# A change to a kernel

A Trainium2 kernel in Tile. Each change is traced through the code before it is run; then its result is given, and at the end why.

## The inputs

From the reference program:

~~~python
D_MODEL = 1024
BATCH = 1
SEQ = 512
DEPTH = 2
GRID_W = 64
CTX_LEN = 256
EPS = 1e-6
NEG_INF = -1e30
ROPE_THETA = 10000.0
Q_BLOCK = 128
DA_HEADS = 4
DA_HEAD_DIM = 64
DA_QK_WIDTH = DA_HEADS * 2 * DA_HEAD_DIM
DA_V_WIDTH = DA_HEADS * 2 * DA_HEAD_DIM
ROPE_AXIS = DA_HEAD_DIM // 2
ROPE_HALF = ROPE_AXIS // 2
SG_CHUNK = 128
SG_GROUPS = 4
SG_WIDTH = 512
SG_GROUP_DIM = SG_WIDTH // SG_GROUPS
NA_HEADS = 8
NA_HEAD_DIM = 64
NA_WIDTH = NA_HEADS * NA_HEAD_DIM
NA_ROWS_MAX = 8
NA_COLS = 16
N_BRANCH = 3
BRANCH_WIDTH = 512
OFF_KA = 0
OFF_VA = OFF_KA + DA_QK_WIDTH
OFF_KC = OFF_VA + DA_V_WIDTH
OFF_VC = OFF_KC + NA_WIDTH
KV_COLS = OFF_VC + NA_WIDTH
OFF_QA = KV_COLS
OFF_QC = OFF_QA + DA_QK_WIDTH
OFF_ZB = OFF_QC + NA_WIDTH
OFF_GATE = OFF_ZB + 2 * SG_WIDTH
IN_COLS = OFF_GATE + N_BRANCH * D_MODEL
N_GROUPS = 4
EXPERTS_PER_GROUP = 8
N_EXPERTS = N_GROUPS * EXPERTS_PER_GROUP
TOP_K = 2
D_EXPERT = 512
MOE_BLOCK = 128
~~~

The reference program's inputs, by name, type and shape:

~~~text
x: float32 [1, 512, 1024]
c: float32 [1, 1024]
ctx: float32 [1, 256, 1024]
c_ctx: float32 [1024]
w_ada: float32 [2, 1024, 6144]
b_ada: float32 [2, 6144]
g_norm_mix: float32 [2, 1024]
g_norm_ffn: float32 [2, 1024]
w_in: float32 [2, 1024, 7168]
da_lambda: float32 [2, 4, 64]
da_subln_g: float32 [2, 128]
sg_ln_g: float32 [2, 512]
sg_ln_b: float32 [2, 512]
sg_w: float32 [2, 4, 128, 128]
sg_b: float32 [2, 4, 128]
na_rpb: float32 [2, 8, 15, 31]
w_branch: float32 [2, 3, 512, 1024]
w_out: float32 [2, 1024, 1024]
moe_w_group: float32 [2, 1024, 4]
moe_b_group: float32 [2, 4]
moe_w_router: float32 [2, 1024, 32]
moe_b_router: float32 [2, 32]
moe_w_gate: float32 [2, 32, 1024, 512]
moe_w_up: float32 [2, 32, 1024, 512]
moe_w_down: float32 [2, 32, 512, 1024]
g_final: float32 [1024]
~~~

## The kernel

This version passes the check below. Parts that the changes do not touch are left out, as marked.

~~~python
import math
from contextlib import ExitStack
import numpy as np
import concourse.bass as bass
import concourse.tile as tile
from concourse import mybir
from concourse.bass import ds
from concourse._compat import with_exitstack
F32 = mybir.dt.float32
F32R = mybir.dt.float32r
BF = mybir.dt.bfloat16
I32 = mybir.dt.int32
AF = mybir.ActivationFunctionType
ALU = mybir.AluOpType
AX = mybir.AxisListType
PSUM = bass.MemoryType.PSUM
DRAM = bass.MemoryType.DRAM
D = 1024
KC = 8
TL = 512
TC = 256
T0 = TL + TC
EPS = 1e-6
NEG = -1e30
NE = 32
NOV = (12, 8)
OOB = 1.0e6
SWAP = [i ^ 16 for i in range(32)]
# ... lines 29 to 31 left out
def backbone(ctx: ExitStack, tc: tile.TileContext, a, out, dbg=None):
    nc = tc.nc
    dbg = dbg or {}
    V, S, G, PE, SP = nc.vector, nc.scalar, nc.gpsimd, nc.tensor, nc.sync
    const = ctx.enter_context(tc.tile_pool(name="const", bufs=1))
    big = ctx.enter_context(tc.tile_pool(name="big", bufs=2))
    dram = ctx.enter_context(tc.tile_pool(name="dram", bufs=1, space=DRAM))
    ctx.enter_context(tc.manual_schedule())
    jp = const.tile([128, 128], F32, name="jp")
    G.iota(jp, pattern=[[1, 128]], base=0, channel_multiplier=-1, allow_small_or_imprecise_dtypes=True)
    ident = const.tile([128, 128], F32, name="ident")
    V.tensor_scalar(ident, jp, 0.0, None, op0=ALU.is_equal)
    tri = const.tile([128, 128], BF, name="tri")
    V.tensor_scalar(tri, jp, 0.0, None, op0=ALU.is_gt)
    ones = const.tile([128, 128], F32, name="ones")
    V.memset(ones, 1.0)
    onesb = const.tile([128, 128], BF, name="onesb")
    V.memset(onesb, 1.0)
    epst = const.tile([128, 1], F32, name="epst")
    V.memset(epst, EPS)
    mhalf = const.tile([128, 1], F32, name="mhalf")
    V.memset(mhalf, -0.5)
    pidx = const.tile([128, 1], F32, name="pidx")
    G.iota(pidx, pattern=[[0, 1]], base=0, channel_multiplier=1, allow_small_or_imprecise_dtypes=True)
    io128 = const.tile([128, 128], F32, name="io128")
    G.iota(io128, pattern=[[1, 128]], base=0, channel_multiplier=0, allow_small_or_imprecise_dtypes=True)
    cvec = const.tile([128, KC, 2], F32, name="cvec")
    SP.dma_start(cvec, a["cond"])
    S.activation(cvec, cvec, AF.Silu)
    vecs = const.tile([128, 5, KC], F32, name="vecs")
    SP.dma_start(vecs, a["gvec"])
    bada = const.tile([128, 2, 48], F32, name="bada")
    SP.dma_start(bada, a["b_ada"])
    gsub = const.tile([128, 2], F32, name="gsub")
    SP.dma_start(gsub, a["gsub"])
    lamv = big.tile([128, 2, 4, 64], F32, tag="big", name="lamv")
    SP.dma_start(lamv, a["lam"].rearrange("(o l) f d -> o l f d", o=1).to_broadcast([128, 2, 4, 64]))
    rbias = const.tile([128, 2, 36], F32, name="rbias")
    SP.dma_start(rbias, a["rbias"].rearrange("(o l) e -> o l e", o=1).to_broadcast([128, 2, 36]))
    modT = [const.tile([128, 2, 48], F32, name=f"mod{l}") for l in range(2)]
    nlam = const.tile([128, 2], F32, name="nlam")
    gpost = const.tile([128, 2], F32, name="gpost")
    lt = big.tile([128, 2, 2, 64], F32, tag="big", name="lt")
    ls = const.tile([128, 2, 2], F32, name="ls")
# ... lines 76 to 85 left out
    hnext = dram.tile([128, KC, T0], F32, name="hnext")
    yd = [[dram.tile([128, 4, T0], F32, name=f"yd{l}{i}") for i in range(3)] for l in range(2)]
    sgd = [dram.tile([TL, 512], F32, name=f"sgd{l}") for l in range(2)]
    xs = [dram.tile([(T0, TL)[l], D], F32, name=f"xs{l}") for l in range(2)]
    yb = [dram.tile([2 * (T0, TL)[l], D], F32, name=f"yb{l}") for l in range(2)]
    def split(hi, lo, x):
        S.copy(hi, x)
        V.tensor_sub(lo, x, hi.bitcast(F32))
    def mm3(ps, parts):
        n = len(parts)
        for i, (lh, ll, rh, rl) in enumerate(parts):
            PE.matmul(ps, lh, rh, start=(i == 0), stop=False)
            PE.matmul(ps, lh, rl, start=False, stop=False)
            PE.matmul(ps, ll, rh, start=False, stop=(i == n - 1))
    def mixer(l, hsrc):
        last = l == 1
        TT = TL if last else T0
        NT = TT // 128
        st = ExitStack()
        wp = st.enter_context(tc.tile_pool(name=f"w{l}", bufs=3))
        p1s = ExitStack()
        p1 = p1s.enter_context(tc.tile_pool(name=f"p1{l}", bufs=1))
        pps = ExitStack()
        pp = pps.enter_context(tc.tile_pool(name=f"pp{l}", bufs=1, space=PSUM))
        mod = modT[l]
        mA = p1.tile([128, 2, KC], F32, name="mA")
# ... lines 112 to 126 left out
        raw, ready, at = {}, {}, {"n": 0}
        def wload(i):
            if i < len(seq) and i not in raw:
                k = seq[i]
                src = {"ada": lambda: a["w_ada"][k[1], k[2]], "in": lambda: a["w_in"][l, k[1]],
                       "out": lambda: a["w_out"][l, k[1]]}[k[0]]()
                t = wp.tile([128, KC, 256], F32, tag="wr", name="wr", bufs=2)
                SP.dma_start(t, src)
                raw[i] = t
        def wsplit(i):
            if i < len(seq) and i not in ready:
                t = raw[i]
                if seq[i][0] == "ada":
                    ready[i] = t
                else:
                    h = wp.tile([128, KC, 256], F32R, tag="wh", name="wh", bufs=2)
                    lo = wp.tile([128, KC, 256], F32R, tag="wl", name="wl", bufs=2)
                    split(h, lo, t)
                    ready[i] = (h, lo)
        def unit(*want):
            i = at["n"]
            assert seq[i] == want, (seq[i], want)
            at["n"] += 1
            for j in range(2):
                wload(i + j)
            wsplit(i)
            return ready[i]
        def ahead():
            i = at["n"]
            wsplit(i)
            if i < len(seq) and seq[i][0] != "ada":
                wload(i + 1)
        def ada(al, n, pool, tagp, tagt):
            w = unit("ada", al, n)
            ps = pool.tile([128, 512], F32, tag=tagp, name="adaps", bufs=3)
            for k in range(KC):
                PE.matmul(ps[:2, :256], cvec[:, k, :], w[:, k, :], start=(k == 0), stop=(k == KC - 1))
            row = wp.tile([2, 256], F32, tag="row", name="row", bufs=2)
            S.copy(row, ps[:2, :256])
            pt = pool.tile([128, 512], F32, tag=tagt, name="adat", bufs=1)
            for j in range(2):
                PE.transpose(pt[:, 2 * j:2 * j + 2], row[:, j * 128:(j + 1) * 128], ident[:2, :2])
            for j in range(2):
                ch = 2 * n + j
                V.tensor_scalar_add(modT[al][:, :, ch], pt[:, 2 * j:2 * j + 2], bada[:, al, ch:ch + 1])
        if l == 0:
            for n in range(8):
                ada(0, n, pp, "pj", "tr")
# ... lines 175 to 178 left out
        for i in range(2):
            t = p1.tile([128, 4, T0], F32, tag="v", name="ht", bufs=2)
            (SP, S)[i].dma_start(t, hsrc[:, 4 * i:4 * i + 4, :])
            ht.append(t)
        psl = pp.tile([128, 512], F32, tag="pj", name="nl", bufs=3)
        psc = pp.tile([128, 512], F32, tag="pj", name="nx", bufs=3)
        for k in range(KC):
            sq = p1.tile([128, T0], F32, tag="sc", name="sq", bufs=4)
# ... lines 187 to 189 left out
        rstd = p1.tile([128, T0], F32, tag="sc", name="rstd", bufs=4)
# ... lines 191 to 193 left out
        xh = big.tile([128, KC, T0], F32R, tag="big", name="xh")
        xl = big.tile([128, KC, T0], F32R, tag="big", name="xl")
        for k in range(KC):
            t = p1.tile([128, T0], F32, tag="sc", name="xn", bufs=4)
# ... lines 198 to 202 left out
        cos = p1.tile([128, TL], F32, name="cos")
        SP.dma_start(cos, a["cos"])
        sin = p1.tile([128, TL], F32, name="sin")
        SP.dma_start(sin, a["sin"])
        Q = [p1.tile([128, 2, 2, T0], F32R, name=f"Q{i}") for i in range(2)]
# ... lines 208 to 210 left out
        def proj_w(w, sub, lo, n, tag="pj"):
            ps = pp.tile([128, 512], F32, tag=tag, name="pj", bufs=3)
            wh, wl = w
            c = slice(sub * 128, sub * 128 + 128)
            mm3(ps[:, :n], [(wh[:, k, c], wl[:, k, c], xh[:, k, lo:lo + n], xl[:, k, lo:lo + n]) for k in range(KC)])
            return ps
        def proj_x(w, nt):
            ps = pp.tile([128, 512], F32, tag="pj", name="pjx", bufs=3)
            wh, wl = w
            c = slice(nt * 128, nt * 128 + 128)
            mm3(ps[:, :256], [(xh[:, k, c], xl[:, k, c], wh[:, k, :], wl[:, k, :]) for k in range(KC)])
            return ps
        vv = p1.tile([128, 6, 512], F32, tag="v", name="vv", bufs=2)
# ... lines 224 to 230 left out
        sgw = p1.tile([128, 2, 4, 128], F32, tag="E", name="sgw", bufs=2)
        S.dma_start(sgw, a["sgw"][l])
        sgb = p1.tile([128, 2, 512], F32, tag="E", name="sgb", bufs=2)
        S.dma_start(sgb, a["sgb"][l].rearrange("(o v) n -> o v n", o=1).to_broadcast([128, 2, 512]))
        lng = p1.tile([128, 512], F32, tag="wT", name="lng", bufs=2)
        S.dma_start(lng, a["sgln"][l, 0:1].to_broadcast([128, 512]))
        lnb = p1.tile([128, 512], F32, tag="wT", name="lnb", bufs=2)
        S.dma_start(lnb, a["sgln"][l, 1:2].to_broadcast([128, 512]))
        for nt in range(NT):
            bs = p1.tile([128, 6], F32, tag="sm", name="bs", bufs=8)
            V.bn_stats(bs, vv[:, nt, :])
            mv = p1.tile([128, 4], F32, tag="sm", name="mv", bufs=8)
# ... lines 243 to 253 left out
        uT = p1.tile([128, 4, T0], F32, tag="v", name="uT", bufs=2)
# ... lines 255 to 264 left out
        for n in range(NT):
            var = 0 if n < 4 else 1
            ps = pp.tile([128, 512], F32, tag="pj", name="sgp", bufs=3)
# ... lines 268 to 270 left out
            t = p1.tile([128, 512], F32, tag="sc", name="sgt", bufs=4)
# ... lines 272 to 281 left out
        def proj_v(u, nm):
            if u in (4, 10):
                vs_[nm] = p1.tile([128, 6, 512], F32, tag="v", name=nm, bufs=2)
            v = vs_[nm]
            w = unit("in", u)
            for nt in range(6):
                if nt == 2:
                    ahead()
                ps = proj_x(w, nt)
                S.copy(v[:, nt, (u % 2) * 256:(u % 2 + 1) * 256], ps[:, :256])
                yield
        def rope(ps):
            sh = p1.tile([128, TL], F32, tag="sc", name="sh", bufs=4)
            V.stream_shuffle(sh, ps, SWAP)
            t = p1.tile([128, TL], F32, tag="sc", name="rt", bufs=4)
            V.tensor_mul(t, ps, cos)
            V.tensor_mul(sh, sh, sin)
            V.tensor_add(t, t, sh)
            return t
        def putq(q, m, dst, src_rows, x):
            S.copy(q[src_rows, m, 0, dst], x)
            V.tensor_sub(q[src_rows, m, 1, dst], x, q[src_rows, m, 0, dst].bitcast(F32))
        def pair(u, i, da, res):
            w = unit("in", u)
            K = p1.tile([128, 2, T0], F32R, tag="K", name="K", bufs=2)
# ... lines 307 to 338 left out
        S_pool = {}
        def da_units(h):
            box = {}
            def make(qb):
                lat = qb < 4
                nk = T0 if lat else TC
                k0 = 0 if lat else TL
                nkt = nk // 128
                c = slice(qb * 128, qb * 128 + 128)
                t = {}
                def A():
                    K, q = kqs[h]
                    if qb == 0:
                        box["y"] = p1.tile([128, T0], F32, tag="ych", name="ych", bufs=1)
                    s = S_pool["p"].tile([128, 2, T0], F32, tag="S", name="S", bufs=1)
                    for m in range(2):
                        b = (512, 256)[m] if lat else TC
                        for (o, n) in ((0, b), (b, nk - b)):
                            if n:
                                mm3(s[:, m, o:o + n], [(q[:, m, 0, c], q[:, m, 1, c], K[:, 0, k0 + o:k0 + o + n],
                                                        K[:, 1, k0 + o:k0 + o + n])])
                    sm = t["sm"] = p1.tile([128, 8], F32, tag="sm", name="sm", bufs=8)
                    V.tensor_reduce(sm[:, 0:2], s[:, :, :nk], axis=AX.X, op=ALU.max)
                    V.tensor_scalar_mul(sm[:, 0:2], sm[:, 0:2], -0.125)
                    e = t["e"] = p1.tile([128, 2, T0], F32, tag="E", name="E", bufs=2)
                    for m in range(2):
                        S.activation(e[:, m, :nk], s[:, m, :nk], AF.Exp, bias=sm[:, m:m + 1], scale=0.125,
                                     accum_out=sm[:, 2 + m:3 + m])
                def B():
                    sm, e = t["sm"], t["e"]
                    V.reciprocal(sm[:, 4:6], sm[:, 2:4])
                    V.tensor_mul(sm[:, 5:6], sm[:, 5:6], nlam[:, l:l + 1])
                    V.tensor_scalar_mul(e[:, 1, :nk], e[:, 1, :nk], sm[:, 5:6])
                    V.scalar_tensor_tensor(e[:, 0, :nk], e[:, 0, :nk], sm[:, 4:5], e[:, 1, :nk],
                                           op0=ALU.mult, op1=ALU.add)
                def C():
                    sm, e = t["sm"], t["e"]
                    wT = p1.tile([128, 6, 128], F32, tag="wT", name="wT", bufs=2)
                    for g in range(0, nkt, 3):
                        n = min(3, nkt - g)
                        tr = pp.tile([128, 512], F32, tag="tr", name="tr", bufs=1)
                        for i in range(n):
                            PE.transpose(tr[:, i * 128:(i + 1) * 128], e[:, 0, (g + i) * 128:(g + i + 1) * 128], ident)
                        dst = wT[:, g:g + n, :].rearrange("p a b -> p (a b)")
                        if g:
                            V.tensor_copy(dst, tr[:, :n * 128])
                        else:
                            S.copy(dst, tr[:, :n * 128])
                    o = pp.tile([128, 512], F32, tag="o", name="o", bufs=1)
                    for i in range(nkt):
                        PE.matmul(o[:, :128], wT[:, i, :], vs_["va"][:, k0 // 128 + i, h * 128:(h + 1) * 128],
                                  start=(i == 0), stop=(i == nkt - 1))
                    yo = t["yo"] = p1.tile([128, 128], F32, tag="yo", name="yo", bufs=2)
                    S.activation(yo, o[:, :128], AF.Square, accum_out=sm[:, 6:7])
                    V.tensor_scalar(sm[:, 6:7], sm[:, 6:7], 1.0 / 128, EPS, op0=ALU.mult, op1=ALU.add)
                    G.tensor_tensor(sm[:, 7:8], sm[:, 6:7], mhalf, op=ALU.pow)
                    V.tensor_scalar_mul(yo, o[:, :128], sm[:, 7:8])
                def Dd():
                    tr = pp.tile([128, 512], F32, tag="tr", name="trq", bufs=1)
                    PE.transpose(tr[:, :128], t["yo"], ident)
                    S.activation(box["y"][:, c], tr[:, :128], AF.Copy, scale=gpost[:, l:l + 1])
                    if qb == NT - 1:
                        G.dma_start(yd[l][0][:, h, :TT], box["y"][:, :TT])
                return A, B, C, Dd
            return [make(qb) for qb in range(NT)]
        VT = ((0, 1), (1, 2), (2, 3), (0, 3))
        def na_units(hp):
            box = {}
            def make(m, j):
                h = 2 * hp + m
                r = slice(m * 64, m * 64 + 64)
                vs = slice(h * 64, h * 64 + 64)
                lat = j < 4
                t = {}
                if lat:
                    segs = (((0, 0, 256), (256, 512, 256)), ((0, 128, 256), (256, 512, 256)),
                            ((0, 256, 512),), ((0, 0, 128), (128, 384, 384)))[j]
                    blocks = [(slice(j * 128, j * 128 + 128), segs, VT[j] + (4, 5))]
                else:
                    blocks = [(slice(TL + b * 128, TL + b * 128 + 128), ((256 * b, 512, 256),), (4, 5)) for b in range(2)]
                nb = len(blocks)
                def A():
                    K, q = kqs[4 + hp]
                    if m == 0 and j == 0:
                        box["y"] = p1.tile([128, T0], F32, tag="ych", name="ych", bufs=1)
                    if j == 0:
                        bt = box["b", m] = p1.tile([128, 3, 256], F32, tag="bias", name="bt", bufs=2)
                        S.dma_start(bt, a["nab"][l, h])
                        V.tensor_scalar_mul(bt, bt, 8.0)
                    s = S_pool["p"].tile([128, 512], F32, tag="S", name="S", bufs=3)
                    for c, segs_, _ in blocks:
                        for o_, k_, n in segs_:
                            mm3(s[:, o_:o_ + n], [(q[:, m, 0, c], q[:, m, 1, c], K[:, 0, k_:k_ + n], K[:, 1, k_:k_ + n])])
                    sm = t["sm"] = p1.tile([128, 8], F32, tag="sm", name="sm", bufs=8)
                    if lat:
                        V.tensor_add(s[:, :256], s[:, :256], box["b", m][:, (0, 1, 1, 2)[j], :])
                    sv = s.rearrange("p (b k) -> p b k", b=nb)
                    V.tensor_reduce(sm[:, 0:nb], sv, axis=AX.X, op=ALU.max)
                    V.tensor_scalar_mul(sm[:, 0:nb], sm[:, 0:nb], -0.125)
                    e = t["e"] = p1.tile([128, 512], F32, tag="E", name="En", bufs=2)
                    ev = t["ev"] = e.rearrange("p (b k) -> p b k", b=nb)
                    for b in range(nb):
                        S.activation(ev[:, b], sv[:, b], AF.Exp, bias=sm[:, b:b + 1], scale=0.125,
                                     accum_out=sm[:, 2 + b:3 + b])
                def B():
                    sm, ev = t["sm"], t["ev"]
                    V.reciprocal(sm[:, 4:4 + nb], sm[:, 2:2 + nb])
                    for b in range(nb):
                        V.tensor_scalar_mul(ev[:, b], ev[:, b], sm[:, 4 + b:5 + b])
                def C():
                    e = t["e"]
                    tr = pp.tile([128, 512], F32, tag="tr", name="tr", bufs=1)
                    for i in range(4):
                        PE.transpose(tr[:, i * 128:(i + 1) * 128], e[:, i * 128:(i + 1) * 128], ident)
                    pT = p1.tile([128, 4, 128], F32, tag="wT", name="pT", bufs=2)
                    (S.copy if j % 2 else V.tensor_copy)(pT.rearrange("p a b -> p (a b)"), tr)
                    if j == 0 or j == 4:
                        box["o"] = pp.tile([128, 512], F32, tag="o", name="o", bufs=1)
                    o = box["o"]
                    i = 0
                    for b, (c, _, vts) in enumerate(blocks):
                        dst = o[:64, c] if lat else o[:64, b * 128:(b + 1) * 128]
                        for ii, vt in enumerate(vts):
                            PE.matmul(dst, vs_["vc"][:, vt, vs], pT[:, i, :], start=(ii == 0), stop=(ii == len(vts) - 1))
                            i += 1
                    ych = box["y"]
                    if j == 3:
                        S.copy(ych[r, 0:128].rearrange("p (o c) -> p o c", o=2),
                               o[:64].rearrange("p (o c) -> p o c", o=8)[:, 0:8:7, :])
                        S.copy(ych[r, 128:512], o[:64, 64:448])
                    if j == 4:
                        S.copy(ych[r, TL:], o[:64, :TC])
                def Dd():
                    if m == 1 and j == (3 if last else 4):
                        G.dma_start(yd[l][2][:, hp, :TT], box["y"][:, :TT])
                return A, B, C, Dd
            return [make(m, j) for m in range(2) for j in range(4 if last else 5)]
        vs_ = {}
        kqs = []
        def one(al, n):
            ada(al, n, pp, "pj", "tr")
            ahead()
            yield
        def work(k):
            if k[0] == "ada":
                return one(k[1], k[2])
            u = k[1]
            if u in (4, 5):
                return proj_v(u, "va")
            if u in (10, 11):
                return proj_v(u, "vc")
            return pair(u, u - 6, True, kqs) if u < 10 else pair(u, u - 8, False, kqs)
# ... lines 491 to 493 left out
        NP = {4: 6, 5: 6, 10: 6, 11: 6}
        def pieces(us):
            for k in us:
                yield from work(k)
        units = []
# ... lines 499 to 504 left out
        S_pool["p"] = sp_s.enter_context(tc.tile_pool(name=f"sda{l}", bufs=1, space=PSUM))
        for i in range(8):
            n = first[i + 1] - first[i]
            np_ = sum(1 if k[0] == "ada" else NP.get(k[1], 3 if last else 4) for k in beside[i])
            fs = pieces(beside[i])
            done = 0
            if i == 4:
                sp_s.close()
                S_pool["p"] = sp_s.enter_context(tc.tile_pool(name=f"sna{l}", bufs=1, space=PSUM))
            for x in range(n):
                k = first[i] + x
                units[k][0]()
                if k >= 1:
                    units[k - 1][2]()
                if k >= 2:
                    units[k - 2][3]()
                while done < np_ * (x + 1) // n:
                    next(fs, None)
                    done += 1
                units[k][1]()
            for _ in fs:
                pass
        N = len(units)
        units[N - 1][2]()
        units[N - 2][3]()
        units[N - 1][3]()
# ... lines 531 to 534 left out
        p2 = p2s.enter_context(tc.tile_pool(name=f"p2{l}", bufs=1))
        pp = p2s.enter_context(tc.tile_pool(name=f"pq{l}", bufs=1, space=PSUM))
        mt = p2.tile([128, KC, T0], F32, name="mt")
        segs = ((0, TL),) if last else ((0, TL), (TL, TC))
        def pw(lw, kk, rhs, rl):
            for o, n in segs:
                ps = pp.tile([128, 512], F32, tag="pg", name="pg", bufs=4)
                mm3(ps[:, :n], [(lw[0](k), lw[1](k), rhs(k, o, n), rl(k, o, n)) for k in range(kk)])
                yield o, n, ps
        braw = {}
        blist = [(i, cp) for i in (1, 0, 2) for cp in range(4)]
        def bpre(x):
            if x < len(blist) and x not in braw:
                i, cp = blist[x]
                t = p2.tile([128, 4, 256], F32, tag="br", name="br", bufs=2)
                SP.dma_start(t, a["w_branch"][l, i, cp])
                braw[x] = t
        for bi, i in enumerate((1, 0, 2)):
            yr = p2.tile([128, 4, T0], F32, tag="y4", name="yr", bufs=4)
            S.dma_start(yr[:, :, :TT], yd[l][i][:, :, :TT])
            yh = p2.tile([128, 4, T0], F32R, tag="y4", name="yh", bufs=4)
            yl = p2.tile([128, 4, T0], F32R, tag="y4", name="yl", bufs=4)
            for k in range(4):
                split(yh[:, k, :TT], yl[:, k, :TT], yr[:, k, :TT])
            for cp in range(4):
# ... lines 560 to 564 left out
                bh = p2.tile([128, 4, 256], F32R, tag="bh", name="bh", bufs=2)
                bl = p2.tile([128, 4, 256], F32R, tag="bl", name="bl", bufs=2)
                split(bh, bl, br)
                for sub in range(2):
# ... lines 569 to 572 left out
                    sg = p2.tile([128, T0], F32, tag="sg", name="sg", bufs=3)
# ... lines 574 to 583 left out
        mh = [p2.tile([128, 4, T0], F32R, tag="y4", name="mh", bufs=4) for _ in range(2)]
        ml = [p2.tile([128, 4, T0], F32R, tag="y4", name="ml", bufs=4) for _ in range(2)]
        for k in range(KC):
            split(mh[k // 4][:, k % 4, :TT], ml[k // 4][:, k % 4, :TT], mt[:, k, :TT])
        hT = big.tile([128, KC, T0], F32, tag="big", name="hT")
        for n4 in range(4):
            w = unit("out", n4)
            for sub in range(2):
# ... lines 592 to 595 left out
                hc = p2.tile([128, T0], F32, tag="sg", name="hc", bufs=3)
# ... lines 597 to 605 left out
    def moe(l, hT):
        last = l == 1
        TT = TL if last else T0
        NT = TT // 128
        nov = NOV[l]
        NB = NE + nov
        mod = modT[l]
        st = ExitStack()
        keep = st.enter_context(tc.tile_pool(name=f"k{l}", bufs=1))
        rs_ = ExitStack()
        rp = rs_.enter_context(tc.tile_pool(name=f"r{l}", bufs=1))
        pp = rs_.enter_context(tc.tile_pool(name=f"rps{l}", bufs=1, space=PSUM))
        segs = ((0, TL),) if last else ((0, TL), (TL, TC))
        rw = rp.tile([128, KC, 36], F32, name="rw")
        S.dma_start(rw, a["rw"][:, l])
        mA = rp.tile([128, 2, KC], F32, name="mA2")
# ... lines 622 to 624 left out
        pn = [pp.tile([128, 512], F32, tag=f"n{i}", name=f"pn{i}") for i in range(len(segs))]
        for k in range(KC):
            sq = rp.tile([128, T0], F32, tag="sq", name="sq", bufs=3)
# ... lines 628 to 630 left out
        rstd = rp.tile([128, T0], F32, name="rstd")
        for (o, n), ps in zip(segs, pn):
            S.activation(rstd[:, o:o + n], ps[:, :n], AF.Sqrt, bias=epst, scale=1.0 / D)
        V.reciprocal(rstd[:, :TT], rstd[:, :TT])
        xn = big.tile([128, KC, T0], F32, tag="big", name="xn2")
        lgp = [pp.tile([128, 512], F32, tag=f"n{i}", name=f"lg{i}") for i in range(len(segs))]
# ... lines 637 to 643 left out
        lgT = rp.tile([36, T0], F32, name="lgT")
        for (o, n), ps in zip(segs, lgp):
            S.copy(lgT[:, o:o + n], ps[:36, :n])
        for nt in range(NT):
            xt = rp.tile([128, D], F32, tag="xt", name="xt", bufs=2)
            for g in range(2):
                tr = pp.tile([128, 512], F32, tag="tr", name="tr", bufs=2)
# ... lines 651 to 654 left out
        lps = pp.tile([128, NT, 36], F32, tag="lt", name="lps")
        for nt in range(NT):
            PE.transpose(lps[:, nt, :], lgT[:, nt * 128:(nt + 1) * 128], ident[:36, :36])
        lg = rp.tile([128, NT, 36], F32, name="lg")
        V.tensor_add(lg, lps, rbias[:, l:l + 1, :].to_broadcast([128, NT, 36]))
        def t_(shape, nm, dt=F32):
            return rp.tile([128] + shape, dt, name=nm)
        def bc(x, n):
            return x.rearrange("p (t o) -> p t o", o=1).to_broadcast([128, NT, n])
# ... lines 664 to 666 left out
        def onehot_first(x, mx, n, nm):
            eq = t_([NT, n], nm + "e")
            V.tensor_tensor(eq, x, bc(mx, n), op=ALU.is_equal)
            V.tensor_mul(eq, eq, dsc[:, None, :n].to_broadcast([128, NT, n]))
            km = t_([NT], nm + "k")
            V.reduce_max(km, eq, axis=AX.X)
            V.tensor_tensor(eq, eq, bc(km, n), op=ALU.is_equal)
            ix = t_([NT], nm + "i")
            V.tensor_scalar(ix, km, -1.0, 8.0, op0=ALU.mult, op1=ALU.add)
            return eq, ix
        glog = lg[:, :, 0:4]
        gmx = t_([NT], "gmx")
        V.reduce_max(gmx, glog, axis=AX.X)
# ... lines 680 to 684 left out
        V.reduce_sum(gw, ge, axis=AX.X)
# ... lines 686 to 712 left out
        topw = keep.tile([128, 2, NT], F32, name="topw")
# ... lines 714 to 717 left out
        pps_ = pp.tile([128, NT, NE], F32, tag="pos", name="pps")
        cps = pp.tile([128, NE], F32, tag="cnt", name="cps")
# ... lines 720 to 731 left out
        V.tensor_scalar(ex, cnt, 128.0, None, op0=ALU.is_gt)
# ... lines 733 to 748 left out
        V.reduce_sum(ebf, cmp, axis=AX.X)
        V.tensor_scalar_min(ebf, ebf, float(NE - 1))
        ebi = keep.tile([128, nov], I32, name="ebi")
        V.tensor_copy(ebi, ebf)
        novi = keep.tile([128, 1], I32, name="novi")
        V.tensor_copy(novi, endc[:, NE - 1:NE])
        ips = pp.tile([128, 3, NB], F32, tag="idx", name="ips")
        tmp = t_([NT, NE], "tmp")
        for k in range(2):
# ... lines 758 to 775 left out
            for nt in range(NT):
                po = rp.tile([128, 128], BF, tag="po", name="po", bufs=4)
                V.tensor_scalar(po, io128, pk[:, nt:nt + 1], None, op0=ALU.is_equal)
                bo = rp.tile([128, 3, NB], BF, tag="bo", name="bo", bufs=4)
# ... lines 780 to 788 left out
        gi = keep.tile([128, NB], I32, name="gi")
        si = keep.tile([128, NB], I32, name="si")
# ... lines 791 to 796 left out
        p = st.enter_context(tc.tile_pool(name=f"m{l}", bufs=1))
        pe_s = ExitStack()
        pp = pe_s.enter_context(tc.tile_pool(name=f"eps{l}", bufs=1, space=PSUM))
        mx = big.tile([128, 6144], F32, tag="big", name="mx")
# ... lines 801 to 806 left out
        KK = (8, 8, 4)
        NRAW, LA = 7, 3
        class Stream:
            def __init__(self, units, dyn):
                self.units, self.dyn = units, dyn
                self.raw, self.par = {}, {}
                self.nl = self.ns = self.nu = 0
            def loads(self, upto):
                while self.nl < min(upto, len(self.units)):
                    e, mat, half = self.units[self.nl]
                    kk = KK[mat] // 2
                    t = p.tile([128, 2048], F32, tag="ew", name="ew", bufs=NRAW)
                    src = wview[mat][ds(e, 1) if self.dyn else slice(e, e + 1), :, half * kk:(half + 1) * kk, :]
                    SP.dma_start(t.rearrange("p (k f) -> p k f", k=kk), src.rearrange("o p k f -> (o p) k f"))
                    self.raw[self.nl] = (t, kk)
                    self.nl += 1
            def splits(self, upto):
                while self.ns < min(upto, len(self.units)):
                    self.loads(self.ns + 1)
                    t, kk = self.raw.pop(self.ns)
                    h = p.tile([128, 2048], F32R, tag="eh", name="eh", bufs=LA + 1)
                    lo = p.tile([128, 2048], F32R, tag="el", name="el", bufs=LA + 1)
                    split(h, lo, t)
                    self.par[self.ns] = (h.rearrange("p (k f) -> p k f", k=kk), lo.rearrange("p (k f) -> p k f", k=kk))
                    self.ns += 1
                    self.loads(self.ns + NRAW)
            def get(self, *want):
                i = self.nu
                assert self.units[i][1:] == want
                self.nu += 1
                self.splits(i + 1)
                w = self.par.pop(i)
                return w
            def ahead(self):
                self.splits(self.nu + LA)
        def gather(t, idx):
            G.indirect_dma_start(out=t, out_offset=None, in_=xs[l],
                                 in_offset=bass.IndirectOffsetOnAxis(ap=idx, axis=0),
                                 bounds_check=TT - 1, oob_is_err=False)
        def xpose(t):
            hi = p.tile([128, KC, 128], F32R, tag="xth", name="xth", bufs=2)
            lo = p.tile([128, KC, 128], F32R, tag="xtl", name="xtl", bufs=2)
            for g in range(2):
                tr = pp.tile([128, 512], F32, tag="tr", name="tr", bufs=2)
                for i in range(4):
                    PE.transpose(tr[:, i * 128:(i + 1) * 128], t[:, 4 * g + i::8], ident)
                s = slice(4 * g, 4 * g + 4)
                split(hi[:, s].rearrange("p a b -> p (a b)"), lo[:, s].rearrange("p a b -> p (a b)"), tr)
            return hi, lo
        def gateup(x, st_, i, mid=None):
            hi, lo = x
            pg = pp.tile([128, 512], F32, tag="g", name="pg", bufs=1)
            pu = pp.tile([128, 512], F32, tag="u", name="pu", bufs=1)
# ... lines 860 to 874 left out
        def hpose(hd):
            tr = pp.tile([128, 512], F32, tag="tr", name="trh", bufs=2)
            for i in range(4):
                PE.transpose(tr[:, i * 128:(i + 1) * 128], hd[:, i::4], ident)
            hi = p.tile([128, 4, 128], F32R, tag="hth", name="hth", bufs=2)
            lo = p.tile([128, 4, 128], F32R, tag="htl", name="htl", bufs=2)
            split(hi.rearrange("p a b -> p (a b)"), lo.rearrange("p a b -> p (a b)"), tr)
            return hi, lo
        def down(hh, st_, i, idx):
            hi, lo = hh
            pd = pp.tile([128, 1024], F32, tag="d", name="pd", bufs=1)
# ... lines 886 to 901 left out
        def order(es):
            r = []
            for x, e in enumerate(es):
                r += [(e, 0, 0), (e, 1, 0), (e, 0, 1), (e, 1, 1)]
                if x:
                    r += [(es[x - 1], 2, 0), (es[x - 1], 2, 1)]
            return r + [(es[-1], 2, 0), (es[-1], 2, 1)]
# ... lines 909 to 917 left out
            def mid():
                if e:
                    box["hh"] = hpose(hd)
# ... lines 921 to 929 left out
        nb = nc.values_load(novi[0:1, 0:1], min_val=0, max_val=nov)
        with tc.For_i(0, nb, 1) as b:
            er = SP.value_load(ebi[0:1, ds(b, 1)], min_val=0, max_val=NE - 1)
            ii = p.tile([128, 2], I32, name="ii")
# ... lines 934 to 940 left out
        for nt in range(NT):
            y2 = p.tile([128, 2, D], F32, tag="ew", name="y2", bufs=NRAW)
# ... lines 943 to 946 left out
            for g in range(2):
                tr = pp.tile([128, 512], F32, tag="tr", name="trc", bufs=2)
# ... lines 949 to 961 left out
        pp = st.enter_context(tc.tile_pool(name="fps", bufs=1, space=PSUM))
        ps = pp.tile([128, 512], F32, name="fp")
# ... lines 964 to 968 left out
        S.activation(rstd, ps, AF.Sqrt, bias=epst, scale=1.0 / D)
# ... lines 970 to 986 left out
def _order():
    oc = [0, 7, 1, 2, 3, 4, 5, 6]
    return np.array([r * 64 + o * 8 + c for o in oc for r in range(8) for c in range(8)])
def _units():
    ka, va, kc, vc, qa, qc, zb, gt = 0, 512, 1024, 1536, 2048, 2560, 3072, 4096
    r = np.arange
    u = [r(zb + 512 + i * 256, zb + 512 + (i + 1) * 256) for i in range(2)]
    u += [r(zb + i * 256, zb + (i + 1) * 256) for i in range(2)]
    u += [r(va + i * 256, va + (i + 1) * 256) for i in range(2)]
    u += [np.concatenate([r(ka + h * 128, ka + (h + 1) * 128), r(qa + h * 128, qa + (h + 1) * 128)]) for h in range(4)]
    u += [r(vc + i * 256, vc + (i + 1) * 256) for i in range(2)]
    u += [np.concatenate([r(kc + h * 128, kc + (h + 1) * 128), r(qc + h * 128, qc + (h + 1) * 128)]) for h in range(4)]
    u += [r(gt + i * 1024 + c * 256, gt + i * 1024 + (c + 1) * 256) for i in (1, 0, 2) for c in range(4)]
    return np.concatenate(u)
def _unit_layout(w, kc):
    n = w.shape[1] // 256
    return np.ascontiguousarray(w.reshape(kc, 128, n, 256).transpose(2, 1, 0, 3))
def _rope():
    t = np.arange(512)
    row = (t // 64).astype(np.float32)
# ... lines 1007 to 1014 left out
    cos = np.tile(cos[o].T, (2, 1))
    sin = np.tile((sin * sgn)[o].T, (2, 1))
    return np.ascontiguousarray(cos, dtype=np.float32), np.ascontiguousarray(sin, dtype=np.float32)
def _na_index():
    def toks(octs):
        return np.array([(r, o * 8 + c) for o in octs for r in range(8) for c in range(8)])
    res = []
    for qo, ko in (((0, 1), (0, 7, 1, 2)), ((2, 3), (1, 2, 3, 4)), ((6, 7), (0, 7, 5, 6))):
        q, k = toks(qo), toks(ko)
        cs = np.clip(q[:, 1] - 8, 0, 48)
        ok = (k[None, :, 1] >= cs[:, None]) & (k[None, :, 1] < cs[:, None] + 16)
        dr = k[None, :, 0] - q[:, None, 0] + 7
        dc = np.clip(k[None, :, 1] - q[:, None, 1] + 15, 0, 30)
        res.append((dr, dc, ok))
    return [np.stack(x) for x in zip(*res)]
def arrays(i):
    i = {k: np.asarray(v) for k, v in i.items()}
    r = {}
    od = _order()
    def tr(x):
        return x.T.reshape(KC, 128, -1).transpose(1, 0, 2)
    r["x"] = np.concatenate([tr(i["x"][0][od]), tr(i["ctx"][0])], axis=2)
# ... lines 1037 to 1052 left out
    nb = i["na_rpb"][:, :, dr, dc]
# ... lines 1054 to 1061 left out
def kernel(**inputs):
# ... lines 1063 to 1069 left out
    for name, v in arr.items():
        feeds[f"in_{name}"] = v
        aps[name] = nc.dram_tensor(f"in_{name}", v.shape, _mybir.dt.from_np(v.dtype), kind="ExternalInput").ap()
    out = nc.dram_tensor("out_0", (128, KC, TL), F32, kind="ExternalOutput").ap()
# ... lines 1074 to 1081 left out
~~~

## The check

Each version is built for the chip and then run in the instruction-level simulator with its race detector on. The run must end, and the outputs must be finite and agree with the reference within bounds. A version can fail by a data race, a semaphore race, a deadlock, NaN or inf, wrong values, a read of memory that it has not written, or a refusal by the build. The simulator fills memory that was never written with NaN and refuses most reads of bytes that still belong to an earlier tile. Tile gives a tile its slot at its first write; tiles of one tag take their slots in the order in which the code first writes them, while other ready work may be reordered; a deadlock over slots is found when the kernel is built.

## Change 1, to the kernel above

~~~diff
--- before.py
+++ after.py
@@ -156,22 +156,28 @@
             wsplit(i)
             if i < len(seq) and seq[i][0] != "ada":
                 wload(i + 1)
-        def ada(al, n, pool, tagp, tagt):
+        late = []
+        def ada_end():
+            while late:
+                al, n, ps, row = late.pop(0)
+                for j in range(2):
+                    PE.transpose(ps[:, 256 + 2 * j:258 + 2 * j], row[:, j * 128:(j + 1) * 128], ident[:2, :2])
+                for j in range(2):
+                    ch = 2 * n + j
+                    V.tensor_scalar_add(modT[al][:, :, ch], ps[:, 256 + 2 * j:258 + 2 * j], bada[:, al, ch:ch + 1])
+        def ada(al, n):
             w = unit("ada", al, n)
-            ps = pool.tile([128, 512], F32, tag=tagp, name="adaps", bufs=3)
+            ps = pp.tile([128, 512], F32, tag="pj", name="adaps", bufs=3)
             for k in range(KC):
                 PE.matmul(ps[:2, :256], cvec[:, k, :], w[:, k, :], start=(k == 0), stop=(k == KC - 1))
             row = wp.tile([2, 256], F32, tag="row", name="row", bufs=2)
             S.copy(row, ps[:2, :256])
-            pt = pool.tile([128, 512], F32, tag=tagt, name="adat", bufs=1)
-            for j in range(2):
-                PE.transpose(pt[:, 2 * j:2 * j + 2], row[:, j * 128:(j + 1) * 128], ident[:2, :2])
-            for j in range(2):
-                ch = 2 * n + j
-                V.tensor_scalar_add(modT[al][:, :, ch], pt[:, 2 * j:2 * j + 2], bada[:, al, ch:ch + 1])
+            ada_end()
+            late.append((al, n, ps, row))
         if l == 0:
             for n in range(8):
-                ada(0, n, pp, "pj", "tr")
+                ada(0, n)
+            ada_end()
         V.tensor_scalar_add(mA, mod[:, :, 8:16], 1.0)
         for s in range(2):
             V.tensor_mul(mA[:, s], mA[:, s], vecs[:, l, :])
@@ -346,11 +352,11 @@
                 nkt = nk // 128
                 c = slice(qb * 128, qb * 128 + 128)
                 t = {}
-                def A():
+                def A1():
                     K, q = kqs[h]
                     if qb == 0:
                         box["y"] = p1.tile([128, T0], F32, tag="ych", name="ych", bufs=1)
-                    s = S_pool["p"].tile([128, 2, T0], F32, tag="S", name="S", bufs=1)
+                    s = t["s"] = S_pool["p"].tile([128, 2, T0], F32, tag="S", name="S", bufs=1)
                     for m in range(2):
                         b = (512, 256)[m] if lat else TC
                         for (o, n) in ((0, b), (b, nk - b)):
@@ -360,6 +366,8 @@
                     sm = t["sm"] = p1.tile([128, 8], F32, tag="sm", name="sm", bufs=8)
                     V.tensor_reduce(sm[:, 0:2], s[:, :, :nk], axis=AX.X, op=ALU.max)
                     V.tensor_scalar_mul(sm[:, 0:2], sm[:, 0:2], -0.125)
+                def A2():
+                    sm, s = t["sm"], t["s"]
                     e = t["e"] = p1.tile([128, 2, T0], F32, tag="E", name="E", bufs=2)
                     for m in range(2):
                         S.activation(e[:, m, :nk], s[:, m, :nk], AF.Exp, bias=sm[:, m:m + 1], scale=0.125,
@@ -371,20 +379,20 @@
                     V.tensor_scalar_mul(e[:, 1, :nk], e[:, 1, :nk], sm[:, 5:6])
                     V.scalar_tensor_tensor(e[:, 0, :nk], e[:, 0, :nk], sm[:, 4:5], e[:, 1, :nk],
                                            op0=ALU.mult, op1=ALU.add)
-                def C():
-                    sm, e = t["sm"], t["e"]
-                    wT = p1.tile([128, 6, 128], F32, tag="wT", name="wT", bufs=2)
-                    for g in range(0, nkt, 3):
-                        n = min(3, nkt - g)
-                        tr = pp.tile([128, 512], F32, tag="tr", name="tr", bufs=1)
-                        for i in range(n):
-                            PE.transpose(tr[:, i * 128:(i + 1) * 128], e[:, 0, (g + i) * 128:(g + i + 1) * 128], ident)
-                        dst = wT[:, g:g + n, :].rearrange("p a b -> p (a b)")
-                        if g:
-                            V.tensor_copy(dst, tr[:, :n * 128])
-                        else:
-                            S.copy(dst, tr[:, :n * 128])
-                    o = pp.tile([128, 512], F32, tag="o", name="o", bufs=1)
+                def T():
+                    e = t["e"]
+                    wT = t["wT"] = p1.tile([128, 6, 128], F32, tag="wT", name="wT", bufs=2)
+                    tr = pp.tile([128, 512], F32, tag="tr", name="tr", bufs=1)
+                    o = t["o"] = pp.tile([128, 512], F32, tag="o", name="o", bufs=1)
+                    for i in range(nkt):
+                        dst = tr[:, i * 128:(i + 1) * 128] if i < 4 else o[:, (i - 2) * 128:(i - 1) * 128]
+                        PE.transpose(dst, e[:, 0, i * 128:(i + 1) * 128], ident)
+                    n = min(nkt, 4)
+                    S.copy(wT[:, :n, :].rearrange("p a b -> p (a b)"), tr[:, :n * 128])
+                    if nkt > 4:
+                        V.tensor_copy(wT[:, 4:, :].rearrange("p a b -> p (a b)"), o[:, 256:])
+                def AV():
+                    sm, o, wT = t["sm"], t["o"], t["wT"]
                     for i in range(nkt):
                         PE.matmul(o[:, :128], wT[:, i, :], vs_["va"][:, k0 // 128 + i, h * 128:(h + 1) * 128],
                                   start=(i == 0), stop=(i == nkt - 1))
@@ -392,14 +400,15 @@
                     S.activation(yo, o[:, :128], AF.Square, accum_out=sm[:, 6:7])
                     V.tensor_scalar(sm[:, 6:7], sm[:, 6:7], 1.0 / 128, EPS, op0=ALU.mult, op1=ALU.add)
                     G.tensor_tensor(sm[:, 7:8], sm[:, 6:7], mhalf, op=ALU.pow)
-                    V.tensor_scalar_mul(yo, o[:, :128], sm[:, 7:8])
-                def Dd():
-                    tr = pp.tile([128, 512], F32, tag="tr", name="trq", bufs=1)
-                    PE.transpose(tr[:, :128], t["yo"], ident)
-                    S.activation(box["y"][:, c], tr[:, :128], AF.Copy, scale=gpost[:, l:l + 1])
+                def Y():
+                    S.activation(t["yo"], t["o"][:, :128], AF.Copy, scale=t["sm"][:, 7:8])
+                def Dd(o):
+                    o = t["o"] if o is None else o
+                    PE.transpose(o[:, 128:256], t["yo"], ident)
+                    S.activation(box["y"][:, c], o[:, 128:256], AF.Copy, scale=gpost[:, l:l + 1])
                     if qb == NT - 1:
                         G.dma_start(yd[l][0][:, h, :TT], box["y"][:, :TT])
-                return A, B, C, Dd
+                return dict(A1=A1, A2=A2, B=B, T=T, AV=AV, Y=Y, D=Dd, t=t)
             return [make(qb) for qb in range(NT)]
         VT = ((0, 1), (1, 2), (2, 3), (0, 3))
         def na_units(hp):
@@ -417,7 +426,7 @@
                 else:
                     blocks = [(slice(TL + b * 128, TL + b * 128 + 128), ((256 * b, 512, 256),), (4, 5)) for b in range(2)]
                 nb = len(blocks)
-                def A():
+                def A1():
                     K, q = kqs[4 + hp]
                     if m == 0 and j == 0:
                         box["y"] = p1.tile([128, T0], F32, tag="ych", name="ych", bufs=1)
@@ -425,16 +434,18 @@
                         bt = box["b", m] = p1.tile([128, 3, 256], F32, tag="bias", name="bt", bufs=2)
                         S.dma_start(bt, a["nab"][l, h])
                         V.tensor_scalar_mul(bt, bt, 8.0)
-                    s = S_pool["p"].tile([128, 512], F32, tag="S", name="S", bufs=3)
+                    s = t["s"] = S_pool["p"].tile([128, 512], F32, tag="S", name="S", bufs=3)
                     for c, segs_, _ in blocks:
                         for o_, k_, n in segs_:
                             mm3(s[:, o_:o_ + n], [(q[:, m, 0, c], q[:, m, 1, c], K[:, 0, k_:k_ + n], K[:, 1, k_:k_ + n])])
                     sm = t["sm"] = p1.tile([128, 8], F32, tag="sm", name="sm", bufs=8)
                     if lat:
                         V.tensor_add(s[:, :256], s[:, :256], box["b", m][:, (0, 1, 1, 2)[j], :])
-                    sv = s.rearrange("p (b k) -> p b k", b=nb)
-                    V.tensor_reduce(sm[:, 0:nb], sv, axis=AX.X, op=ALU.max)
+                    V.tensor_reduce(sm[:, 0:nb], s.rearrange("p (b k) -> p b k", b=nb), axis=AX.X, op=ALU.max)
                     V.tensor_scalar_mul(sm[:, 0:nb], sm[:, 0:nb], -0.125)
+                def A2():
+                    sm = t["sm"]
+                    sv = t["s"].rearrange("p (b k) -> p b k", b=nb)
                     e = t["e"] = p1.tile([128, 512], F32, tag="E", name="En", bufs=2)
                     ev = t["ev"] = e.rearrange("p (b k) -> p b k", b=nb)
                     for b in range(nb):
@@ -445,38 +456,39 @@
                     V.reciprocal(sm[:, 4:4 + nb], sm[:, 2:2 + nb])
                     for b in range(nb):
                         V.tensor_scalar_mul(ev[:, b], ev[:, b], sm[:, 4 + b:5 + b])
-                def C():
+                def T():
                     e = t["e"]
                     tr = pp.tile([128, 512], F32, tag="tr", name="tr", bufs=1)
                     for i in range(4):
                         PE.transpose(tr[:, i * 128:(i + 1) * 128], e[:, i * 128:(i + 1) * 128], ident)
-                    pT = p1.tile([128, 4, 128], F32, tag="wT", name="pT", bufs=2)
-                    (S.copy if j % 2 else V.tensor_copy)(pT.rearrange("p a b -> p (a b)"), tr)
+                    pT = t["pT"] = p1.tile([128, 4, 128], F32, tag="wT", name="pT", bufs=2)
+                    S.copy(pT.rearrange("p a b -> p (a b)"), tr)
+                def AV():
                     if j == 0 or j == 4:
                         box["o"] = pp.tile([128, 512], F32, tag="o", name="o", bufs=1)
-                    o = box["o"]
+                    o, pT = box["o"], t["pT"]
                     i = 0
                     for b, (c, _, vts) in enumerate(blocks):
                         dst = o[:64, c] if lat else o[:64, b * 128:(b + 1) * 128]
                         for ii, vt in enumerate(vts):
                             PE.matmul(dst, vs_["vc"][:, vt, vs], pT[:, i, :], start=(ii == 0), stop=(ii == len(vts) - 1))
                             i += 1
-                    ych = box["y"]
+                def Y():
+                    o, ych = box["o"], box["y"]
                     if j == 3:
                         S.copy(ych[r, 0:128].rearrange("p (o c) -> p o c", o=2),
                                o[:64].rearrange("p (o c) -> p o c", o=8)[:, 0:8:7, :])
                         S.copy(ych[r, 128:512], o[:64, 64:448])
                     if j == 4:
                         S.copy(ych[r, TL:], o[:64, :TC])
-                def Dd():
                     if m == 1 and j == (3 if last else 4):
-                        G.dma_start(yd[l][2][:, hp, :TT], box["y"][:, :TT])
-                return A, B, C, Dd
+                        G.dma_start(yd[l][2][:, hp, :TT], ych[:, :TT])
+                return dict(A1=A1, A2=A2, B=B, T=T, AV=AV, Y=Y, D=None, t=t)
             return [make(m, j) for m in range(2) for j in range(4 if last else 5)]
         vs_ = {}
         kqs = []
         def one(al, n):
-            ada(al, n, pp, "pj", "tr")
+            ada(al, n)
             ahead()
             yield
         def work(k):
@@ -513,21 +525,36 @@
                 S_pool["p"] = sp_s.enter_context(tc.tile_pool(name=f"sna{l}", bufs=1, space=PSUM))
             for x in range(n):
                 k = first[i] + x
-                units[k][0]()
-                if k >= 1:
-                    units[k - 1][2]()
-                if k >= 2:
-                    units[k - 2][3]()
-                while done < np_ * (x + 1) // n:
+                u = units[k]
+                v = units[k - 1] if k else None
+                w = units[k - 2] if k > 1 else None
+                if v:
+                    v["T"]()
+                u["A1"]()
+                if w and w["D"] and not v["D"]:
+                    w["D"](None)
+                if v:
+                    v["AV"]()
+                u["A2"]()
+                if w and w["D"] and v["D"]:
+                    w["D"](v["t"]["o"])
+                goal = np_ * (x + 1) // n
+                if done < goal:
                     next(fs, None)
                     done += 1
-                units[k][1]()
+                u["B"]()
+                if v:
+                    v["Y"]()
+                while done < goal:
+                    next(fs, None)
+                    done += 1
             for _ in fs:
                 pass
-        N = len(units)
-        units[N - 1][2]()
-        units[N - 2][3]()
-        units[N - 1][3]()
+        u = units[-1]
+        u["T"]()
+        u["AV"]()
+        u["Y"]()
+        ada_end()
         sp_s.close()
         pps.close()
         p1s.close()
~~~

### Trace

1. The diff, in order.
- `ada`: drops the `adat` tile (tag `tr`). The transposes go to columns 256:260 of its own `pj` tile (bufs 3), deferred through `late` and `ada_end`. `row` has bufs 2.
- `if l == 0`: an `ada_end()` follows the eight calls.
- `da_units`: A becomes A1/A2 (`t["s"]`). C becomes T/AV/Y. T puts transposes 4 and 5 into `o[:, 256:]`. `Dd(o)` writes `o[:, 128:256]` instead of a `tr` tile. Y scales on ScalarE.
- `na_units`: the same split, with the output copy and DMA in Y and D=None.
- Driver: new order T, A1, D(None), AV, A2, D(v's o), one piece, B, Y, remaining pieces.
- Tail: T, AV, Y, `ada_end()`.

2. `ada` geometry. The matmul writes `ps[:2, :256]`, `S.copy(row, ps[:2, :256])` reads it, and the transposes write `ps[:, 256:258]` and `ps[:, 258:260]` on 128 partitions. The tile is 2 KiB, one bank. Each transpose takes [2,128] with `ident[:2, :2]` and gives [128,2]. The adds read exactly those columns. A start flag clears bits but not data (the Trainium skill, PSUM page), and the k=7 matmul has already ended its group. No value is lost.

3. Does the retained `ps` starve `pj`? First trips: ada 0 takes one slot, and `late` is empty. Ada 1 takes a second slot, copies its row, then `ada_end` finishes tile 0. Ada 7 leaves one tile, closed by the `ada_end()` after the loop, before `psl` and `psc` take two. Rows: row n+1 is written while row n lives, which is two of two; row n is consumed before row n+2.
In the unit loop one retained tile may outlive many projections. `proj_x` tiles are copied out before the yield, so the other two slots suffice if slots come from those that are free. Strict rotation would return to the held slot. The `big` pool is informative: `hT` is handed to `moe`, where `xn2` and then `mx` follow on two slots. Freed slots are reusable out of rotation provided `hT` is still read at the combine, whose lines are left out. Allocation from a free pool is also how the tile scheduler is described. `pair` is partly left out. `NP.get(k[1], 3 if last else 4)` fits one projection per piece, so holding three tiles together is improbable, but this stays the less visible point.

4. Are the deferred `modT` values in time? For l=0, `mA` reads chunks 8:16. Units 0 to 7 write chunks 0 to 15, and `ada_end()` stands before that line. Later adas run in `pieces`. Each is finished by the next ada, and the last by the tail's `ada_end()`, which precedes `pps.close()`, so its PSUM tile is still valid. Layer 1's modulation is read only after layer 0's mixer. Any ada call in the omitted p2 lines cannot be judged.

5. T for a latent da unit, nkt=6. i=0..3 fill `tr` 0:512; i=4 gives `o[:, 256:384]`; i=5 gives `o[:, 384:512]`. Copies: `wT[:, :4]` from 512 columns and `wT[:, 4:]` from 256 columns. For a context unit nkt=2, n=2, only `tr[:, :256]` is read, and `o` is first written in AV. Every column read has been written.

6. Can AV damage the transposes sharing its bank? AV's first matmul has start=True on `o[:, :128]`. It clears bits, not data, and the VectorE copy of `o[:, 256:]` precedes AV in code. The copy and the matmul share a bank, but Tile serialises same-bank pairs of different engines within one tensor, so there is no collision. Matmuls complete in program order (TensorE page).

7. D into v's `o`, at k=2: w=0, v=1. T(1) writes o1's upper half and AV(1) completes columns 0:128. Only then does D(0) transpose yo0 into `o[:, 128:256]`. Its start flag could have broken an open group, but AV's group stopped at `i == nkt - 1`. Y(1) then reads 0:128, data unchanged. Columns 128:256 are used by nothing else. yo0 got its final value in Y(0) at k=1.

8. Slots of `o`, bufs 1. o0: first written in T(0) at k=1, last read in Y(0) at k=1. o1: T(1) at k=2, last read in Y(1) at k=2. No overlap. At the boundary let F be the first na unit (24 in layer 0, 16 in layer 1). k=F: v=F-1 is da, D(F-2) uses its o, then Y(F-1). k=F+1: w=F-1, v=F is na, so `w["D"](None)` uses w's own o before `v["AV"]()` first writes the na o. T of na takes only `tr`. The slot is therefore free in code order, and every da unit gets D exactly once.

9. Na `o`. Layer 0, m=0: AV j=0 opens it, j=1..3 add their column ranges, Y(3) reads it at the end of that iteration, and AV(4) opens the next one an iteration later. Y(4) reads `:TC`, written by its two blocks. Layer 1 goes from j=3 to the next m's j=0 the same way. The order closes it.

10. `tr`, bufs 1: only T uses it now. Its copies stand in the same T, ahead of the next T, so the slot turns over.

11. SBUF rings. `yo`, bufs 2: AV(v) opens yo(v) while yo(w) waits for D in the same iteration. That makes two; yo(w) is freed before the next AV. `E`: e(k-1) ends in T at the start of iteration k, before A2(k). `wT`: opened in T, ended in AV. `sm`: A1 to the next iteration's Y, about two of eight. `ych`, bufs 1: D(last of head) sends its DMA at L+2, and the next head first writes at L+3. The first na write is Y(F+3), after D(F-1) at F+1. All fit.

12. `S` in the da phase is 6144 bytes, three banks; with pj 3, tr 1 and o 1 it makes eight. A1(k) writes it and A2(k) reads it before A1(k+1). At i=4 `sp_s.close()` comes after A2(F-1), and the remaining T/AV/Y of F-1 never touch `t["s"]`.

13. Does T before A1, or pieces after Y, alter values? T reads `e` after B of the previous iteration. AV still precedes this iteration's pieces, as C did, so `va`/`vc` are produced no later relative to their use. K and Q are read only in A1, which still precedes those pieces.

14. Y's operand: `S.activation(..., AF.Copy, scale=t["sm"][:, 7:8])` is a per-partition fp32 pointer scale that GpSimd's pow writes in AV. ScalarE takes such a scale and reads PSUM. Output `yo` is fp32 SBUF. Legal, and Tile orders the engines.

15. Tail: unit N-1 is na. The last loop trip already ran AV and Y of N-2. T, AV, Y of N-1 emit the final copy and DMA (j=4, or j=3 in the last layer). The new driver names `u`, `v`, `w` shadow nothing in the printed nested functions, which bind their own.

16. Weighing. No printed line gives a certain fault. The riskiest new access is D's transpose into a live `o`; it is closed by AV's `stop=(i == nkt - 1)` standing before it and by the unused columns 128:256. The residual risk is a slot deadlock from the held `pj` tile, if omitted lines of `pair` hold three at once. The forecast is a pass.

Verdict before the run: it passes the check (chance of passing: 87 in 100).

### Result

The version passed the check.

## Why change 1 passed

A near version deadlocked:

~~~text
DeadlockException: Deadlock detected!
Tile wr_3984 (needed by I-3985, InstDMACopy from kernel.py::134) is waiting for a slot of tag 'wr' (without tag= or offset=, a tile's tag is its name) of pool 'w0' (bufs=2); all of that tag's slots are held by wr_3646, wr_3939.
Tile o_3704 (needed by I-3705, InstMatmult from kernel.py::474) is waiting for a slot of tag 'o' (without tag= or offset=, a tile's tag is its name) of pool 'pp0' (bufs=1); all of that tag's slots are held by o_3654.
If the tiles on a line above must be live at the same time, raise bufs= for their tag or give some of them another tag.
  line 1099, in kernel: with _tile.TileContext(nc) as tc:
~~~

From that version to this one:

~~~diff
--- before.py
+++ after.py
@@ -532,9 +532,11 @@
                     v["T"]()
                 u["A1"]()
+                if w and w["D"] and not v["D"]:
+                    w["D"](None)
                 if v:
                     v["AV"]()
                 u["A2"]()
-                if w and w["D"]:
-                    w["D"](v["t"].get("o"))
+                if w and w["D"] and v["D"]:
+                    w["D"](v["t"]["o"])
                 goal = np_ * (x + 1) // n
                 if done < goal:
~~~

The fragile place is the hand-over from the da units to the na units, because tag `o` has `bufs=1`. At the second na unit, `w` is the last da unit and `v` the first na unit. That `w` still has to transpose `yo` into an `o` tile, and na units keep theirs in `box["o"]`, not in `t`.

In the near version `w["D"](v["t"].get("o"))` received None there, so `Dd` fell back to `w`'s own `o`, after `v["AV"]()`. The na matmul in AV needs the only slot, and that slot frees only after the later `Dd`. The message shows this shape: `o_3704`, needed by matmul I-3705, waits while `o_3654` holds the slot. `o_3654` is likely the last da unit's tile; the message does not name the unit. The `wr` line is likely a consequence, work queued behind the stuck matmul.

The version that passes calls `w["D"](None)` before AV under `if w and w["D"] and not v["D"]`. The old tile then has its last read before the new one's first write. Da-to-da pairs keep D after AV, writing `v["t"]["o"]`, which is already live. The rule, a slot taken at first write and held until the tile's last use, comes from the check's text and the message.

On a chip. No chip run of this version is shown, and a pass in the simulator leaves that open.

The trace in hindsight. Step 8 decided it: it walked `o` across the boundary and found `w["D"](None)` ahead of `v["AV"]()`, the exact order whose reversal deadlocked. Step 16 names D's transpose into a live `o` as riskiest; the run of the near version points to the slot order of step 8 instead. Step 3 rested on a guess about slot reuse and on left-out lines of `pair`; the pass settles that the held `pj` tile causes no build deadlock here. Step 10's "only T uses it now" also rests on left-out lines, since `proj_w` takes a `tag` argument whose callers are not printed. Step 4 left possible ada calls in omitted lines open; the pass shows no fault from them in the simulator.

To carry over. When software-pipelined stages share a PSUM tag with `bufs=1` and the unit type changes mid-stream, walk the boundary iteration and check that the old tile's last use is written before the new tile's first write.
